# A change to a kernel

A Trainium2 kernel in Tile. Each change is traced through the code before it is run; then its result is given, and at the end why.

## The inputs

From the reference program:

~~~python
D_MODEL = 1024
BATCH = 1
SEQ = 512
DEPTH = 2
N_A = max(1, DEPTH // 2)
N_B = DEPTH - N_A
HGRN_HEADS = 8
HGRN_DK = D_MODEL // HGRN_HEADS
HGRN_DV = D_MODEL // HGRN_HEADS
HGRN_FDIM = HGRN_HEADS * HGRN_DK
HGRN_CHUNK = 16
SB_HEADS = 8
SB_HEAD_DIM = 128
SB_DIM = SB_HEADS * SB_HEAD_DIM
SB_QBLOCK = 128
PEER_HEADS = 4
PEER_NKEYS = 128
PEER_N = PEER_NKEYS * PEER_NKEYS
PEER_DK = 256
PEER_TOPK = 16
PEER_TOKEN_BLOCK = 128
NORM_EPS = 1e-6
DEPTH_2 = 1
H_A = 4
DK_A = 128
DV_A = 128
W_A = H_A * DV_A
CONV_W = 4
CHUNK = 64
H_B = 4
R_KV = 128
DV_B = 128
W_B = H_B * DV_B
H_IDX = 8
D_IDX = 64
TOPK_MAX = 256
Q_BLOCK = 128
N_BUCKETS = 32
MAX_EXACT = 16
MAX_DIST = 128
EPS = 1e-6
SPLITS = (3 * W_A, W_A, H_A, H_A, H_B * R_KV, R_KV, W_B, H_IDX * D_IDX, D_IDX, H_IDX)
SPLIT_OFFSETS = (3072 // 2, 2048, 2052, 2056, 2568, 2696, 3208, 3720, 3784)
D_IN = 3792
_drawn_inputs = setup_inputs
def setup_inputs(seed=0):
    out = dict(first_inputs(seed))
    for name, value in second_inputs(seed + 1).items():
        if name != "x":
            out[name + "_2"] = value
    return out
def setup_inputs(seed=0):
    import zlib
    import numpy as np
    out = dict(_drawn_inputs(seed))
    spreads = {}
    factors = {'norm_mix_g': 5.547,
     'norm_ffn_g': 11.333,
     'hgrn_lb_logits': 3.596,
     'hgrn_onorm_g': 7.281,
     'kv_ada_b': 5.399,
     'kv_norm_g': 7.911,
     'final_norm_g': 2.695,
     'b_ada_2': 4.402,
     'g_gdn_2': 27.914,
     'g_kv_2': 8.0,
     'rel_bias_2': 2.828,
     'g_post_2': 10.834}
    for name, (base, spread) in spreads.items():
        noise = np.random.default_rng([zlib.crc32(name.encode()), seed]).standard_normal(out[name].shape)
        drawn = base * np.exp(spread * noise) if base else spread * noise
        out[name] = __import__('jax').numpy.asarray(drawn.astype(out[name].dtype))
    for name, factor in factors.items():
        out[name] = (out[name] * factor).astype(out[name].dtype)
    return out
~~~

## The kernel

This version passes the check below. Parts that the changes do not touch are left out, as marked.

~~~python
import math
from contextlib import ExitStack
import numpy as np
import concourse.bass as bass
import concourse.tile as tile
from concourse import mybir
from concourse._compat import with_exitstack
F = mybir.dt.float32
BF = mybir.dt.bfloat16
I32 = mybir.dt.int32
U32 = mybir.dt.uint32
AF = mybir.ActivationFunctionType
OP = mybir.AluOpType
AX = mybir.AxisListType
PSUM = bass.MemoryType.PSUM
DRAM = bass.MemoryType.DRAM
D = 1024
KC = 8
NB = 4
EPS = 1e-6
NEG = -1e30
MARK = -3e38
GATHER_BUFS = 8
UNITS = {(0, 0): 188, (0, 2): 226, (1, 0): 222, (1, 2): 373}
PACE = {(0, 0): 1.05, (0, 2): 1.05, (1, 0): 1.05, (1, 2): 1.1}
ADA_PACE = 0.97
ADA_HOLD = 5
W_BUFS = 4
KEEP = {("hgrn_w_in", 8), ("hgrn_w_in", 11), ("kv_w", 0), ("w_in_2", 0)}
ARENA = 15488
PE_SLOTS = {(0, 0): (8, 8), (0, 1): (16, 16), (0, 2): (14, 14), (0, 3): (12, 12),
            (1, 0): (12, 12), (1, 1): (12, 12), (1, 2): (10, 10), (1, 3): (4, 20)}
STAIRS = [(0, 1, 16, 0), (1, 1, 8, 16), (2, 2, 5, 24), (4, 4, 3, 34), (8, 8, 1, 46)]
NCAND = 54
assert all(j < w for i0, n, w, _ in STAIRS for i in range(i0, i0 + n) for j in range(16) if (i + 1) * (j + 1) <= 16)
def constants():
    i = np.arange(128)
    r, c = i[:, None], i[None, :]
    f = lambda m: np.asarray(m, np.float32)
    one = np.ones((128, 128), np.float32)
    parts = [
        ("ident", f(r == c)),
        ("anti", f(r + c == 127)),
        ("ones", one),
        ("ntri", -f(r >= c)),
        ("nones", -one),
        ("before", f(r < c)),
    ]
    same = lambda n: (r // n) == (c // n)
    parts.append(("hg0", f(same(16) & (r <= c))))
    for lv, m in enumerate((16, 32, 64)):
        parts.append((f"hg{lv + 1}", f(same(2 * m) & (r % (2 * m) < m) & (c % (2 * m) >= m))))
    parts.append(("tri64", f(same(64) & (r <= c))))
    parts.append(("same64", f(same(64))))
    for lv, m in enumerate((1, 2, 4, 8, 16, 32)):
        parts.append((f"inv{lv}", f(same(2 * m) & (r % (2 * m) < m) & (c % (2 * m) >= m))))
    parts.append(("negm", np.where(c <= r, 0.0, NEG).astype(np.float32)))
    parts.append(("nafter", np.where(r >= c, NEG, 0.0).astype(np.float32)))
    parts.append(("scan", np.tile(f(np.arange(512) % 16 != 0), (128, 1))))
    parts.append(("iota", np.tile(f(np.arange(16)), (128, 1))))
    first = np.array([o for _, n, w, o in STAIRS for o in range(o, o + n * w, w)])
    parts.append(("first", np.tile(f(first), (128, 1))))
    parts.append(("step", np.tile(f(np.diff(first, prepend=0)), (128, 1))))
    parts = dict(parts)
    at, cols = {}, 0
    order = ["ident", "ones", "iota", "first", "step", "hg0", "hg1", "hg2", "hg3", "scan", "ntri", "nones", "before", "nafter", "anti", "tri64",
             "same64", "inv0", "inv1", "inv2", "inv3", "inv4", "inv5", "negm"]
    for n in order:
        at[n] = (cols, parts[n].shape[1])
        cols += parts[n].shape[1]
    main = np.ascontiguousarray(np.concatenate([parts[n] for n in order], 1))
    n = np.maximum(np.arange(640) - 127, 0)
    nf = np.maximum(n, 1).astype(np.float32)
    large = 16 + (np.log(nf / np.float32(16)) / np.float32(math.log(8.0)) * np.float32(16)).astype(np.int32)
    bucket = np.where(n < 16, n, np.minimum(large, 31))
    onehot = f(np.arange(32)[:, None] == bucket[None, :])
    return main, at, np.ascontiguousarray(onehot)
def interleave(*gens):
    live = list(gens)
    while live:
        for g in list(live):
            try:
                yield next(g)
            except StopIteration:
                live.remove(g)
def run(g):
    for _ in g:
        pass
@with_exitstack
def kernel_body(ctx: ExitStack, tc: tile.TileContext, a, at, out):
    nc = tc.nc
    ctx.enter_context(tc.manual_schedule(engines={mybir.EngineType.SP}))
    sb = ctx.enter_context(tc.tile_pool(name="sb", bufs=1))
    ps = ctx.enter_context(tc.tile_pool(name="ps", bufs=1, space=PSUM))
    dr = ctx.enter_context(tc.tile_pool(name="dr", bufs=1, space=DRAM))
    V, A, T, G, SP = nc.vector, nc.scalar, nc.tensor, nc.gpsimd, nc.sync
    def S(name, shape, dt=F, bufs=1, tag=None):
        return sb.tile(list(shape), dt, name=name, tag=tag or name, bufs=bufs)
    def t2():
        return S("t2", [128, 512], bufs=6)
    def s1(n=1):
        return S("s1", [128, n], bufs=8, tag="s1" if n == 1 else f"s{n}")
    def mmt():
        return ps.tile([128, 512], F, name="mm", bufs=2)
    def axt():
        return ps.tile([128, 512], F, name="ax", bufs=2)
    def pot():
        return ps.tile([128, 512], F, name="po", bufs=2)
    LNEXP, SIGM, GELU = "natural_log_exp_and_others", "sigmoid_and_others", "gelu_and_others"
    SETS = {AF.Exp: LNEXP, AF.Ln: LNEXP, AF.Sigmoid: SIGM, AF.Gelu: GELU}
    table = {"set": None, "load": None, "ops": []}
    after = mybir.DependencyInfo(mybir.DependencyClass.NoSync, mybir.DependencyReason.DATA)
    def act(out_, in_, fn, **kw):
        s = SETS.get(fn)
        if s and table["set"] != s:
            ld = A.preload_act_table_set(s)
            for i in table["ops"]:
                tc.add_manual_dep(ld.ins, i.ins.name, after, reason="table")
            table.update(set=s, load=ld, ops=[])
        i = A.activation(out_, in_, fn, **kw)
        if s:
            tc.add_manual_dep(i.ins, table["load"].ins.name, after, reason="table")
            table["ops"].append(i)
    def mm(o, lhsT, rhs, start=True, stop=True, **kw):
        T.matmul(o, lhsT, rhs, start=start, stop=stop, **kw)
    def tt(o, x, y, op):
        V.tensor_tensor(o, x, y, op=op)
    def ts(o, x, s, op, s2=None, op2=None):
        if op2 is None:
            V.tensor_scalar(o, x, s, None, op0=op)
        else:
            V.tensor_scalar(o, x, s, s2, op0=op, op1=op2)
    def stt(o, x, s, y, op, op2, **kw):
        V.scalar_tensor_tensor(o, x, s, y, op0=op, op1=op2, **kw)
    def four(p):
        return p.rearrange("p (a b) -> p a b", a=4)
    def each(m):
        return m.unsqueeze(1).to_broadcast([128, 4, 128])
    def b3(ap, n):
        return ap.unsqueeze(2).to_broadcast([ap.shape[0], ap.shape[1], n])
    kept = {}
    def piece(name, i):
        if (name, i) in kept:
            return kept[name, i]
        o, n = at["pieces"][name][i]
        if (name, i) not in KEEP:
            t = S("w", [128, KC, 256], bufs=W_BUFS)
        elif (name, i) == ("hgrn_w_in", 8):
            t = AR(50, KC, 256)
        else:
            t = S("keep", [128, KC, 256])
        t = t[:, :, :n]
        if (name, i) in KEEP:
            kept[name, i] = t
        SP.dma_start(t, a[name][o:o + 128 * KC * n].rearrange("(p k n) -> p k n", p=128, k=KC))
        return t
    def pieces_out(name):
        ts_ = []
        for i in range(4):
            t = S("w", [128, KC, 256], bufs=W_BUFS).rearrange("p a b -> p (a b)").rearrange("p (k n) -> p k n", k=4)
            SP.dma_start(t, a[name][i])
            ts_.append([t[:, k] for k in range(4)])
        return ts_
    def halves_out(name):
        ts_ = [[] for _ in range(4)]
        for i in range(4):
            for j in range(2):
                t = S("g", [128, D], bufs=GATHER_BUFS).rearrange("p (k n) -> p k n", k=2)
                SP.dma_start(t, a[name][i][:, 2 * j:2 * j + 2])
                ts_[i] += [t[:, 0], t[:, 1]]
        return ts_
    def out_part(p, ws, half, xT, t0, ks, first=0, last=7):
        for k in ks:
            mm(p, xT[:, k, t0:t0 + 128], ws[2 * (k // 4) + half][k % 4], k == first, k == last)
    arena = S("arena", [128, ARENA])
    def AR(kb, *shape, dt=F):
        o, n = int(kb * 256), int(np.prod(shape))
        assert o + n <= ARENA, (kb, shape)
        v = arena[:, o:o + n]
        if dt != F:
            v = v.bitcast(dt)
        if len(shape) == 2:
            v = v.rearrange("p (a b) -> p a b", a=shape[0])
        elif len(shape) == 3:
            v = v.rearrange("p (a b c) -> p a b c", a=shape[0], b=shape[1])
        return v
    C = {}
    def load_constants(names, dst, q):
        c0 = at[names[0]][0]
        c1 = sum(at[names[-1]])
        q.dma_start(dst[:, :c1 - c0], a["cst"][:, c0:c1])
        for n in names:
            o, w = at[n]
            C[n] = dst[:, o - c0:o - c0 + w]
    eps = S("eps", [128, 1])
    one = S("one", [128, 1])
    H = [S(f"h{b}", [128, D]) for b in range(NB)]
# ... lines 198 to 202 left out
    ident = C["ident"]
    SP.dma_start(H[0], x_rows[0:128])
    vecs = {n: cols[:, o:o + w] for n, (o, w) in at["vecs"].items()}
    def rms(src, n):
        junk = S("junk", [128, D], BF)
        v = S("rms", [128, 4], bufs=4)
        act(junk[:, :n], src, AF.Square, accum_out=v[:, 0:1])
        act(v[:, 1:2], v[:, 0:1], AF.Ln, scale=1.0 / n, bias=eps)
        act(v[:, 2:3], v[:, 1:2], AF.Exp, scale=-0.5)
        return v[:, 2:3]
    def norm_T(src, ga, sh, dst, t0, wide=None):
        r = rms(src, D)
        dg = S("dg" if wide is None else "dgv", [128, 128], bufs=3)
        ts(dg, ident, r, OP.mult)
        yield
        for half in range(2):
# ... lines 219 to 227 left out
    def projT(p, w, c0, n, xT, Tn):
        for k in range(KC):
            mm(p[:n, :Tn], w[:, k, c0:c0 + n], xT[:, k, :Tn], k == 0, k == KC - 1)
    def proj(p, w, n, xT, t0):
        for k in range(KC):
            mm(p[:, :n], xT[:, k, t0:t0 + 128], w[:, k, :n], k == 0, k == KC - 1)
    def add_gated(b, half, p, gate):
        sl = slice(half * 512, half * 512 + 512)
        tmp = t2()
        tt(tmp, p, gate[:, sl], OP.mult)
        tt(H[b][:, sl], H[b][:, sl], tmp, OP.add)
    def residual(w, xT, blks, gate):
        ws = pieces_out(w)
        for i, b in enumerate(blks):
            for half in range(2):
                p = mmt()
                for k in range(0, KC, 4):
                    out_part(p, ws, half, xT, i * 128, range(k, k + 4))
                    yield
                add_gated(b, half, p, gate)
                yield
    loads = [SP]
    def ada(cact, name, i, bias, dst):
        acc = S("acc", [128, D], bufs=2)
# ... lines 252 to 264 left out
    def spread(cols, dst):
        for half in range(2):
            p = axt()
            for j in range(4):
                dg = S("dg", [128, 128], bufs=3)
                ts(dg, ident, cols[:, 4 * half + j:4 * half + j + 1], OP.mult)
                mm(p[:, j * 128:(j + 1) * 128], C["ones"], dg)
            A.copy(dst[:, half * 512:half * 512 + 512], p)
            yield
    mods = {}
    def gain(dst, g, scale):
        stt(dst, scale, 1.0, g, OP.add, OP.mult)
    states = AR(16, 8, 128)
    scm = [AR(20 + 2 * i, 4, 128) for i in range(2)]
    turn = {}
    def rot(name, kb, each, n, *shape):
        i = turn[name] = (turn.get(name, -1) + 1) % n
        return AR(kb + i * each, *shape)
# ... lines 283 to 312 left out
    def hgrn_pair(d, blks, og):
# ... lines 314 to 320 left out
        act(kk, fg, AF.Identity, scale=-1.0, bias=one)
# ... lines 322 to 326 left out
        act(en, cum, AF.Exp, scale=-1.0)
# ... lines 328 to 338 left out
        for lv in range(4):
# ... lines 340 to 343 left out
            if lv:
# ... lines 345 to 353 left out
                tt(nx, ev[:, :, 0], ev[:, :, 1], OP.mult)
                e.append(nx)
            yield
        upd = [i for i, b in enumerate(blks) if b < NB - 1]
        pt = axt()
        for hh in range(2):
            for i in upd:
                T.transpose(pt[:, cs[2 * hh + i]], kx[:, cs[2 * hh + i]], ident)
        kn = cum
        for hh in range(2):
            c = slice(hh * 256, hh * 256 + 128 * len(upd))
            A.copy(kn[:, c], pt[:, c])
        yield
# ... lines 367 to 372 left out
        for i, b in enumerate(blks):
            for hh in range(2):
                h, c = 2 * hp + hh, cs[2 * hh + i]
                mm(po[:, c], vn[:, i, cs[hh]], sc[:, 2 * hh + i], True, b == 0)
                if b:
                    mm(po[:, c], states[:, h, :], qd[:, c], False, True)
                if b == 0:
                    A.copy(states[:, h, :], pu[:, c])
                elif i in upd:
                    stt(states[:, h, :], states[:, h, :], e[3][:, 2 * hh + i:2 * hh + i + 1], pu[:, c], OP.mult, OP.add)
            yield
# ... lines 384 to 387 left out
        yield
        act(rn, p, AF.Ln, scale=1.0 / 128, bias=eps)
        act(rn, rn, AF.Exp, scale=-0.5)
        yield
        tt(sq, po, rn, OP.mult)
        tt(og[:, 2 * hp:2 * hp + 2].rearrange("p a b -> p (a b)"), sq, gs, OP.mult)
        yield
    def hgrn(blks, hT, og, hook=None):
        got = []
        yield from hgrn_proj(0, hT, got)
        if hook:
            load_constants(["hg0", "hg1", "hg2", "hg3", "scan"], AR(40, 1024), SP)
            load_subkeys(0, SP)
            for b in range(2, NB):
                SP.dma_start(H[b], x_rows[b * 128:(b + 1) * 128])
        for hp in range(4):
            now, nxt = got, []
            gens = [hgrn_pair(d, blks, og) for d in now]
            if hp < 3:
                gens.append(hgrn_proj(hp + 1, hT, nxt))
            yield from interleave(*gens)
            got = nxt
            if hook and hp == 2:
                yield from hook()
    def norm_blocks(blks, ga, sh, dst):
        for i, b in enumerate(blks):
            yield from norm_T(H[b], ga, sh, dst, i * 128)
    skT = {}
    def load_subkeys(l, q=A):
        skT[l] = S("skT", [128, 8, 128])
        q.dma_start(skT[l], a["peer_subkeys"][l])
    routed, ready = {}, {}
    def top16(src, w, best, idx):
        V.max(best[:, 0:8], src)
        V.max_index(idx[:, 0:8], best[:, 0:8], src)
        V.match_replace(w, best[:, 0:8], src, MARK)
        V.max(best[:, 8:16], w)
        V.max_index(idx[:, 8:16], best[:, 8:16], w)
    def route_q(l, blks, xTs, qTs, then=None):
        ws = [piece("peer_w_q", 4 * l + q) for q in range(4)]
        for b in blks:
            yield from norm_T(H[b], mods[f"A2{l}"], mods[f"sh2{l}"], xTs[b], 0)
            def half(i):
                p = mmt()
                for j in range(4):
                    projT(p[:, j * 128:(j + 1) * 128], ws[2 * i + j // 2], j % 2 * 128, 128, xTs[b], 128)
                    yield
                A.copy(qTs[b][:, 4 * i:4 * i + 4].rearrange("p a b -> p (a b)"), p)
                ready[l, b] = 2 * i + 2
            yield from half(0)
            if then:
                yield from interleave(half(1), then(b))
            else:
                yield from half(1)
    def natural(xT):
        xn = S("xn", [128, D], bufs=2)
        for half in range(2):
            p = axt()
            for j in range(4):
                T.transpose(p[:, j * 128:(j + 1) * 128], xT[:, 4 * half + j], ident)
            A.copy(xn[:, half * 512:half * 512 + 512], p)
            yield
        return xn
    def route_pick(l, b, qT, xT, kb, m=4):
        s = S("rs", [128, 4, 2, 16])
        si = S("ri", [128, 4, 2, 16], U32)
        sf = S("rf", [128, 4, 2, 16])
        best = S("rb", [128, 4, 16])
        flat_ = S("rl", [128, 4, 16], U32)
        fi, ff, ef = S("rfi", [128, 4, 16], U32), S("rff", [128, 4, 16]), S("ref", [128, 2, 4, 16])
        idx = S("idx", [128, 4, 16], I32, bufs=2)
        gt = S("gt", [128, 4, 16], bufs=2)
        cand = AR(kb, 4, 16, 16)
        cs, up, rw = AR(kb + 5, 4, NCAND), s[:, :, 0], fi.bitcast(F)
        xn = None
        for h0 in range(0, 4, m):
            while ready[l, b] < h0 + m:
                yield
            hs = slice(h0, h0 + m)
            for h1 in range(h0, h0 + m, 2):
                p = axt()
                js = range(2 * min(2, m))
                for j in js:
                    mm(p[:, j * 128:(j + 1) * 128], qT[:, 2 * h1 + j], skT[l][:, 2 * h1 + j])
                yield
                for j in js:
                    w = rot("rw", kb + 4, 0.5, 2, 128)
                    h = h1 + j // 2
                    top16(p[:, j * 128:(j + 1) * 128], w[:, :128], s[:, h, j % 2], si[:, h, j % 2])
                    yield
            for i0, n, wd, o in STAIRS:
                tt(cs[:, hs, o:o + n * wd].rearrange("p h (i j) -> p h i j", i=n),
                   s[:, hs, 0, i0:i0 + n].unsqueeze(3).to_broadcast([128, m, n, wd]),
# ... lines 481 to 490 left out
            def at_picks(x):
                return x[:, hs].unsqueeze(3).to_broadcast([128, m, 16, 16])
            def for_picks(x):
                return x.unsqueeze(2).to_broadcast([128, m, 16, 16])
            oh = cand[:, hs]
            V.tensor_copy(ff[:, hs], flat_[:, hs])
# ... lines 497 to 514 left out
            ts(ex, ex, 2.0, OP.mult, float(l * 16384), OP.add)
            tt(idx[:, hs], ex, ef[:, 1, hs], OP.add)
            yield
            if xn is None:
                xn = yield from natural(xT)
        tt(gt, best, best[:, :, 0:1].to_broadcast([128, 4, 16]), OP.subtract)
        act(gt, gt, AF.Exp)
        yield
        sm = ef[:, 0, :, 0]
        V.tensor_reduce(sm, gt, axis=AX.X, op=OP.add)
        V.reciprocal(sm, sm)
        tt(gt, gt, b3(sm, 16), OP.mult)
        routed[l, b] = (idx.rearrange("p a b -> p (a b)"), gt.rearrange("p a b -> p (a b)"), xn)
        yield
    WAIT = object()
    finished = set()
    def after_peer(l, b):
        while (l, b) not in finished:
            yield WAIT
    u_rows = a["peer_u"].rearrange("l n d -> (l n) d")
    v_rows = a["peer_v"].rearrange("l n d -> (l n) d")
    def gather(rows, idx, e):
        t = S("g", [128, D], bufs=GATHER_BUFS)
        G.indirect_dma_start(out=t, out_offset=None, in_=rows,
                             in_offset=bass.IndirectOffsetOnAxis(ap=idx[:, e:e + 1], axis=0))
        return t
    def peer(l, b, g2):
        idx, gt, xn = routed[l, b]
        npe = PE_SLOTS[l, b]
        on_pe = [((e % 32 + 1) * n) // 32 > (e % 32 * n) // 32 for n in npe for e in range(32)]
        npe = sum(npe)
        hid = S("hid", [128, 64], bufs=2)
        w = S("pw", [128, 64], bufs=2)
        junk = S("junkd", [128, D], BF)
        for e in range(64):
            t = gather(u_rows, idx, e)
            stt(junk, t, 1.0, xn, OP.mult, OP.mult, accum_out=hid[:, e:e + 1])
            if e % 32 == 31:
                g = slice(e - 31, e + 1)
                act(w[:, g], hid[:, g], AF.Gelu)
                tt(w[:, g], w[:, g], gt[:, g], OP.mult)
            yield
        acc = S("acc", [128, D], bufs=2)
        vp = ps.tile([128, D], F, name="vp", bufs=1) if npe else None
        first_d, first_p, left = True, True, npe
        for e in range(64):
            t = gather(v_rows, idx, e)
            if on_pe[e]:
                dg = S("dgv", [128, 128], bufs=3)
                act(dg, ident, AF.Copy, scale=w[:, e:e + 1])
                left -= 1
                for half in range(2):
                    sl = slice(half * 512, half * 512 + 512)
                    mm(vp[:, sl], dg, t[:, sl], first_p, left == 0)
                first_p = False
            elif first_d:
                ts(acc, t, w[:, e:e + 1], OP.mult)
                first_d = False
            else:
                stt(acc, t, w[:, e:e + 1], acc, OP.mult, OP.add)
            yield
        if (l, b) == (1, NB - 1):
            tt(acc, acc, g2, OP.mult)
            tt(H[b], H[b], acc, OP.add)
            tt(acc, vp, g2, OP.mult)
        else:
            if npe:
                tt(acc, acc, vp, OP.add)
            tt(acc, acc, g2, OP.mult)
        tt(H[b], H[b], acc, OP.add)
        finished.add((l, b))
    kT = AR(0, 8, 512)
    vN = AR(16, NB, D)
    def keys_values(blks, hT):
        n = len(blks)
        Tn = 128 * n
        c0 = blks[0] * 128
        for q in range(4):
            w = piece("kv_w", q)
            for jj in range(2):
                p = mmt()
                projT(p, w, jj * 128, 128, hT, Tn)
                A.copy(kT[:, 2 * q + jj, c0:c0 + Tn], p[:, :Tn])
                yield
        for half in range(2):
            ws = [piece("kv_w", 4 + 2 * half + q) for q in range(2)]
            for i, b in enumerate(blks):
                p = mmt()
                for q in range(2):
                    proj(p[:, q * 256:(q + 1) * 256], ws[q], 256, hT, i * 128)
                    yield
                A.copy(vN[:, b, half * 512:half * 512 + 512], p)
                yield
    def queries(blks, hT, qT):
        Tn = 128 * len(blks)
        for q in range(4):
            w = piece("sb_w_q", q)
            for jj in range(2):
                p = mmt()
                projT(p, w, jj * 128, 128, hT, Tn)
                act(qT[:, 2 * q + jj, :Tn], p[:, :Tn], AF.Copy, scale=128 ** -0.5)
                yield
    def stick_head(b, h, q, o):
        n = b + 1
        N = 128 * n
# ... lines 620 to 624 left out
        act(l[:, :N], z[:, :N], AF.Abs)
        act(l[:, :N], l[:, :N], AF.Exp, scale=-1.0)
        act(l[:, :N], l[:, :N], AF.Ln, bias=one)
        yield
        stt(s[:, :N], z[:, :N], 0.0, l[:, :N], OP.max, OP.add)
        tt(s[:, b * 128:N], s[:, b * 128:N], C["before"], OP.mult)
        yield
        mm(z[:, b * 128:N], ident, C["nafter"], False, False, skip_group_check=True)
        for j in range(n):
            mm(z[:, j * 128:(j + 1) * 128], C["ntri"], s[:, j * 128:(j + 1) * 128], False, n == 1,
               skip_group_check=True)
            if j:
                mm(z[:, :j * 128].rearrange("p (j t) -> p j t", t=128), C["nones"],
                   s[:, j * 128:(j + 1) * 128].unsqueeze(1).to_broadcast([128, j, 128]), False, j == n - 1,
                   skip_group_check=True)
        yield
        act(l[:, :N], z[:, :N], AF.Exp)
# ... lines 642 to 647 left out
    def stick(blks, qT, oT):
        for i, b in enumerate(blks):
            for h in range(0, 8, 2):
                c = slice(i * 128, i * 128 + 128)
                yield from interleave(*[stick_head(b, hh, qT[:, hh, c], oT[:, hh, c]) for hh in (h, h + 1)])
    sec = {}
    halo = S("halo", [128, 12, 3])
    gst, ikT, ckn, ckT = AR(0, 4, 128), AR(2, 512), AR(4, NB, 128), AR(6, 512)
    def chain(*makes):
        for m in makes:
            yield from m()
    def flat(t):
        return t.rearrange("p a b -> p (a b)")
    def second_setup():
        for nm, src, n in (("dtb", a["dt_bias_2"][0], 4), ("nea", a["a_log_2"][0], 4), ("gkv", a["g_kv_2"][0], 128)):
# ... lines 663 to 670 left out
        A.dma_start(sec["wuv"], a["w_uv_2"][0].rearrange("h r d -> r h d"))
        t = sec["fg"] = S("fg", [128, D], bufs=2, tag="acc")
        A.dma_start(t, a["final_norm_g"].unsqueeze(0).to_broadcast([128, D]))
        V.memset(gst, 0.0)
# ... lines 675 to 679 left out
        A.dma_start(oh, a["onehot"])
        row = AR(30, 640)[:4]
        for c0, c1 in ((0, 512), (512, 640)):
            p = axt()
            mm(p[:4, :c1 - c0], rel, oh[:, c0:c1])
            A.copy(row[:, c0:c1], p[:4, :c1 - c0])
        yield
        scr = dr.tile([4, 640], F, name="bscr")
        A.dma_start(scr, row)
        R = AR(34, 4, 512)
# ... lines 690 to 699 left out
    def second_norm(b, t0, hT):
        r = rms(H[b], D)
        stt(H[b], H[b], r, sec["fg"], OP.mult, OP.mult)
        yield
        wide = ps.tile([128, D], F, name="vp", bufs=1) if b == NB - 1 else None
        yield from norm_T(H[b], mods["A2nd"], mods["sh2nd"], hT, t0, wide)
    def by_heads(hT, Tn, first):
        m = min(512 // Tn, 4)
        p = None
        for j in range(4):
            if j % 2 == 0:
                w = piece("w_in_2", first + j // 2)
            if j % m == 0:
                p = mmt()
            projT(p[:, j % m * Tn:(j % m + 1) * Tn], w, j % 2 * 128, 128, hT, Tn)
            yield (slice(j + 1 - m, j + 1), p[:, :m * Tn]) if (j + 1) % m == 0 else None
# ... lines 716 to 733 left out
    def second_silu(Tn, cv):
        for j in range(0, 12, 512 // Tn):
            x = flat(cv[:, j:j + 512 // Tn])
            sg = t2()
            act(sg, x, AF.Sigmoid)
            tt(x, x, sg, OP.mult)
        yield
    def second_small(b, t0, hT, d):
        p = mmt()
        proj(p, d["w"], 144, hT, t0)
        nat = d["nat"] = S("nat", [128, 144], bufs=2)
        A.copy(nat, p[:, :144])
        yield
    def second_shared(b, d):
        nat = d["nat"]
        r = rms(nat[:, 0:128], 128)
        stt(ckn[:, b, :], nat[:, 0:128], r, sec["gkv"], OP.mult, OP.mult)
        yield
        p = axt()
        T.transpose(p[:, :128], ckn[:, b, :], ident)
        A.copy(ckT[:, b * 128:b * 128 + 128], p[:, :128])
        yield
    def second_index(c0, Tn, hT, iqT):
        w = piece("w_in_2", 15)
        p = mmt()
        projT(p, w, 0, 128, hT, Tn)
        A.copy(ikT[:, c0:c0 + Tn], p[:, :Tn])
        yield
        for r in by_heads(hT, Tn, 12):
            if r:
                A.copy(flat(iqT[:, r[0]]), r[1])
            yield
    def second_gates(Tn, hT, gz, zbs):
        for dst, at_ in ((gz, 6), (zbs, 10)):
            for r in by_heads(hT, Tn, at_):
                if r:
                    A.copy(flat(dst[:, r[0]]), r[1])
                yield
    def gates_silu(Tn, gz, zbs, last):
        m = 512 // Tn
        two = S("acc", [128, D], bufs=2) if last else None
# ... lines 775 to 784 left out
    def dsa_choose(b, d, iqT):
        N = 128 * (b + 1)
# ... lines 787 to 790 left out
        for h0 in range(0, 8, wide):
            if wide == 2:
                p = ps.tile([128, D], F, name="vp", bufs=1)
# ... lines 794 to 821 left out
    def dsa_attend(b, d, qbT, zbs, mix):
        N = 128 * (b + 1)
# ... lines 824 to 867 left out
        act(l4, l4, AF.Exp, scale=-1.0)
# ... lines 869 to 899 left out
    def gdn(b, d, cv, gz, mix):
# ... lines 901 to 945 left out
        for lv in range(6):
# ... lines 947 to 959 left out
            Y = four(t2())
# ... lines 961 to 975 left out
        act(flat(wT), p, AF.Copy, scale=-1.0)
# ... lines 977 to 1003 left out
        act(sq, p, AF.Ln, scale=1.0 / 128, bias=eps)
        act(sq, sq, AF.Exp, scale=-0.5)
# ... lines 1006 to 1011 left out
    def second_out(b, t0, mix, ws):
        pp = []
        if b == NB - 1:
            v2 = ps.tile([128, D], F, name="vp", bufs=1)
# ... lines 1016 to 1037 left out
        act(r, r, AF.Ln, scale=1.0 / D, bias=eps)
        act(r, r, AF.Exp, scale=-0.5)
# ... lines 1040 to 1045 left out
    left = []
    def second(blks):
# ... lines 1048 to 1055 left out
        def of(t, t0):
            return t[:, :, t0:t0 + 128]
        def small():
            for b, t0, d in each_:
                yield from second_norm(b, t0, hT)
            w = piece("w_in_2", 14)
            for b, t0, d in each_:
                d["w"] = w
                yield from second_small(b, t0, hT, d)
        def index():
            yield from second_index(blks[0] * 128, Tn, hT, iqT)
            for b, t0, d in each_:
                yield from second_shared(b, d)
        def conv():
            yield from second_conv(Tn, hT, cv)
            yield from second_silu(Tn, cv)
        def query():
            for r in by_heads(hT, Tn, 8):
                if r:
                    A.copy(flat(qbT[:, r[0]]), r[1])
                yield
        def gates():
            yield from second_gates(Tn, hT, gz, zbs)
        def silu():
            if n == 1:
                while "inverse" not in ds[0]:
                    yield
            yield from gates_silu(Tn, gz, zbs, blks[0] == NB - 1)
            for d in ds:
                d["gates"] = True
        def delta():
            for b, t0, d in each_:
                yield from gdn(b, d, of(cv, t0), of(gz, t0), of(mix, t0))
        def attend():
            for b, t0, d in each_:
                yield from dsa_attend(b, d, of(qbT, t0), of(zbs, t0), of(mix, t0))
        def choose():
            yield from interleave(*[dsa_choose(b, d, of(iqT, t0)) for b, t0, d in each_])
# ... lines 1094 to 1096 left out
        if n == 2:
            yield from index()
            yield from interleave(choose(), chain(conv, query, gates, silu))
            yield from interleave(delta(), attend())
        else:
            if blks[0] < NB - 1:
                yield from conv()
                yield from interleave(delta(), chain(index, gates, silu, choose, query, attend))
                left.append((blks[0], 0, mix))
                return
            ws = halves_out("w_out_2")
            yield from conv()
            yield from interleave(delta(), chain(index, lambda: interleave(choose(), chain(gates, silu, query)), attend))
        if n == 2:
            ws = pieces_out("w_out_2")
        for b, t0, x in left + [(b, t0, mix) for b, t0, _ in each_]:
            yield from second_out(b, t0, x, ws)
    V.memset(eps, EPS)
# ... lines 1115 to 1125 left out
    mx = s1(8)
    tt(mx, vecs["lb"][:, 0:8], vecs["lb"][:, 8:16], OP.max)
    tt(lb0, vecs["lb"][:, 0:8], mx, OP.subtract)
    tt(lb1, vecs["lb"][:, 8:16], mx, OP.subtract)
# ... lines 1130 to 1135 left out
    def ada_l(l, parts):
        names = ["sh1", "sc1", "g1", "sh2", "sc2", "g2"]
        for p in parts:
            i = names.index(p)
            cols = S(f"m{p}{l}", [128, 8])
            yield from ada(cacts["c"], "ada_w", 6 * l + i, vecs["ada_b"][:, 48 * l + 8 * i:48 * l + 8 * i + 8],
                           cols)
            if p in ("sc1", "sc2"):
                n = f"A{p[2]}{l}"
                g = vecs["norm_mix_g" if p == "sc1" else "norm_ffn_g"][:, 8 * l:8 * l + 8]
                gain(cols, g, cols)
                mods[n] = cols
            mods[f"{p}{l}"] = cols
    def ada_other(w, i, cact, bias, name):
        cols = S("m" + name, [128, 8])
        yield from ada(cact, w, i, bias[:, 8 * i:8 * i + 8], cols)
        mods[name] = cols
    def ada_rest():
        yield from ada_l(0, ["g1", "sh2", "sc2", "g2"])
        yield from ada_l(1, ["sh1", "sc1", "g1", "sh2", "sc2", "g2"])
        for i, name in enumerate(("shkv", "Akv")):
            yield from ada_other("kv_ada_w", i, cacts["c"], vecs["kv_ada_b"], name)
        gain(mods["Akv"], vecs["kv_norm_g"], mods["Akv"])
        for i, name in enumerate(("sh2nd", "A2nd", "gcol")):
            yield from ada_other("w_ada_2", i, cacts["c_2"], vecs["b_ada_2"], name)
        gain(mods["A2nd"], vecs["g_pre"], mods["A2nd"])
        tt(mods["gcol"], mods["gcol"], vecs["g_post"], OP.mult)
        mods["ada"] = True
    def row(tag, name):
        t = S(tag, [128, D], bufs=1)
        yield from spread(mods[name], t)
        mods[name + "row"] = t
    def hgrn_stage(blks, hook=None):
        hT, og = AR(0, KC, 256), AR(8, KC, 256)
        yield from norm_blocks(blks, mods["A10"], mods["sh10"], hT)
        yield from hgrn(blks, hT, og, hook)
    def hgrn_end(blks):
        yield from residual("hgrn_w_out", AR(8, KC, 256), blks, mods["g10row"])
    def queries_of(l, blks, kx, kq, then=None):
        xTs = {b: AR(kx + 4 * i, KC, 128) for i, b in enumerate(blks)}
        qTs = {b: AR(kq + 4 * i, KC, 128) for i, b in enumerate(blks)}
        yield from route_q(l, blks, xTs, qTs, then)
    def pick(l, b, kq, kx, kb, m=4):
        i = b % 2
        yield from route_pick(l, b, AR(kq + 4 * i, KC, 128), AR(kx + 4 * i, KC, 128), kb, m)
    def stick_stage(blks):
        hT, qT = AR(32, KC, 256), AR(40, KC, 256)
        yield from norm_blocks(blks, mods["Akv"], mods["shkv"], hT)
        yield from keys_values(blks, hT)
        yield from norm_blocks(blks, mods["A11"], mods["sh11"], hT)
        yield from queries(blks, hT, qT)
        yield from stick(blks, qT, qT)
        yield from residual("sb_w_out", qT, blks, mods["g11row"])
    def stick_setup():
        load_constants(["ntri", "nones", "before", "nafter"], AR(48, 512), A)
        yield
    def subkeys(l):
        load_subkeys(l)
        yield
    def merge(main, side, total, pace):
        n = 256
        count = done = 0
        for _ in main:
            done += 1
            want = min(done * pace / n, 1.0) * total
            while side and count < want:
                step = next(side, side)
                if step is side:
                    side = None
                elif step is WAIT:
                    break
                else:
                    count += 1
        run(side or ())
    def prologue(rest):
        def until(name):
            while name not in mods:
                next(rest)
        early = {}
        def begin():
            ws = pieces_out("hgrn_w_out")
            loads.append(A)
            v2 = ps.tile([128, D], F, name="vp", bufs=1)
            early.update(ws=ws, p=[v2[:, 0:512], v2[:, 512:1024], mmt(), mmt()])
            for i in range(4):
                out_part(early["p"][i], ws, i % 2, AR(8, KC, 256), i // 2 * 128, range(6))
                yield
        yield from hgrn_stage([0, 1], begin)
        until("g10")
        yield from row("g1row", "g10")
        for i in range(4):
            out_part(early["p"][i], early["ws"], i % 2, AR(8, KC, 256), i // 2 * 128, (6, 7))
            add_gated(i // 2, i % 2, early["p"][i], mods["g10row"])
            yield
        until("A20")
        yield from queries_of(0, [0, 1], 0, 8, lambda b: pick(0, b, 8, 0, 44, 1 if b == 0 else 4))
        until("g20")
        yield from row("g2row", "g20")
    run(ada_l(0, ["sh1", "sc1"]))
    rest = ada_rest()
    steps = 0
    for _ in prologue(rest):
        steps += 1
        for _ in range(int(max(steps - ADA_HOLD, 0) * ADA_PACE) - int(max(steps - 1 - ADA_HOLD, 0) * ADA_PACE)):
            next(rest, None)
    run(rest)
    beside = {
        (0, 0): [lambda: hgrn_stage([2, 3]), lambda: hgrn_end([2, 3]), lambda: queries_of(0, [2, 3], 0, 8),
                 lambda: pick(0, 2, 8, 0, 44), lambda: pick(0, 3, 8, 0, 44)],
        (0, 2): [stick_setup, lambda: row("g1row", "g11"), lambda: stick_stage([0, 1]), lambda: subkeys(1),
                 lambda: queries_of(1, [0, 1], 32, 40), lambda: pick(1, 0, 40, 32, 50), lambda: pick(1, 1, 40, 32, 50)],
        (1, 0): [lambda: stick_stage([2, 3]), lambda: queries_of(1, [2, 3], 32, 40),
                 lambda: pick(1, 2, 40, 32, 50), lambda: pick(1, 3, 40, 32, 50)],
        (1, 2): [second_setup, lambda: row("g1row", "gcol"), lambda: second([0, 1]), lambda: after_peer(1, 2), lambda: second([2])],
    }
    for l in range(2):
        for b in (0, 2):
            if b == 0 and l == 1:
                run(row("g2row", "g21"))
            g2 = mods[f"g2{l}row"]
            main = chain(lambda: peer(l, b, g2), lambda: peer(l, b + 1, g2))
            merge(main, chain(*beside[l, b]), UNITS[l, b], PACE[l, b])
    run(second([3]))
PIECES = {n: [(c, c + 256) for c in range(0, w, 256)] for n, w in (
    ("hgrn_w_in", 4096), ("kv_w", 2 * D), ("sb_w_q", D), ("peer_w_q", D))}
PIECES["w_in_2"] = [(c, c + 256) for c in (0, 256, 512, 768, 1024, 1280, 1536, 1792, 2056, 2312, 2696, 2952, 3208, 3464)]
PIECES["w_in_2"] += [(2568, 2696, 2048, 2056, 3784, 3792), (3720, 3784, 3720, 3784)]
def lay(inputs):
    v = {n: np.asarray(x) for n, x in inputs.items()}
    at = {"pieces": {}, "vecs": {}}
    for n, cuts in PIECES.items():
        parts, o = [], 0
        at["pieces"][n] = []
        for w in v[n].reshape(-1, D, v[n].shape[-1]):
            for cs in cuts:
                t = np.concatenate([w[:, c0:c1] for c0, c1 in zip(cs[::2], cs[1::2])], 1)
                parts.append(t.reshape(KC, 128, -1).transpose(1, 0, 2).reshape(-1))
                at["pieces"][n].append((o, t.shape[1]))
                o += parts[-1].size
        v[n] = np.concatenate(parts)
    for n in ("ada_w", "kv_ada_w", "w_ada_2"):
        w = v[n].reshape(-1, D, v[n].shape[-1] // D, D)
        v[n] = w.transpose(0, 2, 1, 3).reshape(-1, D, D)
    for n in ("hgrn_w_out", "sb_w_out", "w_out_2"):
# ... lines 1280 to 1282 left out
    for n, src in (("c", "c"), ("c_2", "c_2"), ("norm_mix_g", "norm_mix_g"), ("lb", "hgrn_lb_logits"),
                   ("onorm", "hgrn_onorm_g"), ("norm_ffn_g", "norm_ffn_g"), ("kv_ada_b", "kv_ada_b"),
                   ("kv_norm_g", "kv_norm_g"), ("b_ada_2", "b_ada_2"), ("g_pre", "g_pre_2"), ("ada_b", "ada_b"),
                   ("g_post", "g_post_2"), ("conv", "conv_w_2"), ("g_gdn", "g_gdn_2")):
        cols.append(v.pop(src).reshape(-1, 128).T)
        at["vecs"][n] = (o, cols[-1].shape[1])
        o += cols[-1].shape[1]
    v["vec"] = np.concatenate(cols, 1)
    at["ncols"] = o
    v["cst"], places, v["onehot"] = constants()
    at.update(places)
    return v, at
def build(nc, inputs):
    v, at = lay(inputs)
    arrays = {}
    args = {}
    for name, x in v.items():
        x = arrays[f"in_{name}_dram"] = np.ascontiguousarray(x)
        args[name] = nc.dram_tensor(f"in_{name}_dram", x.shape, mybir.dt.from_np(x.dtype), kind="ExternalInput").ap()
    out = nc.dram_tensor("out_0_dram", (1, 512, D), F, kind="ExternalOutput").ap()
    with tile.TileContext(nc, schedule_with_timeline_sim=True) as tc:
        kernel_body(tc, args, at, out)
    return arrays
def kernel(**inputs):
    import concourse.bacc as bacc
    from concourse.bass_utils import run_bass_kernel_spmd
    nc = bacc.Bacc("TRN2", target_bir_lowering=False, num_devices=1)
    arrays = build(nc, inputs)
    r = run_bass_kernel_spmd(nc, [arrays], core_ids=[0])
    return r.results[0]["out_0_dram"]
~~~

## The check

Each version is built for the chip and then run in the instruction-level simulator with its race detector on. The run must end, and the outputs must be finite and agree with the reference within bounds. A version can fail by a data race, a semaphore race, a deadlock, NaN or inf, wrong values, a read of memory that it has not written, or a refusal by the build. The simulator fills memory that was never written with NaN and refuses most reads of bytes that still belong to an earlier tile. Tile gives a tile its slot at its first write; tiles of one tag take their slots in the order in which the code first writes them, while other ready work may be reordered; a deadlock over slots is found when the kernel is built. The race detector takes semaphore waits and drains, with what follows from them, as order. Queue order serves between TensorE's matmuls and transposes, except in the row-tile case below; on another engine it does not order a compute instruction's write after an earlier compute instruction's read, whatever the distance. It also counts as data races, when nothing orders them, two engines on one PSUM bank and 32-partition quadrant, reads included; two matmuls from different row tiles of one tiling mode into one bank and quadrant; and two Pool instructions in which different Q7 cores both read or both write the same 16 partitions, the cores being counted from each operand's start partition. A wait on an engine's compute instruction covers its earlier compute instructions. Most reads of SBUF or PSUM bytes last written under another tensor's name are refused, padding included.

## Change 1, to the kernel above

~~~diff
--- before.py
+++ after.py
@@ -20,16 +20,15 @@
 EPS = 1e-6
 NEG = -1e30
 MARK = -3e38
-GATHER_BUFS = 8
-UNITS = {(0, 0): 188, (0, 2): 226, (1, 0): 222, (1, 2): 373}
-PACE = {(0, 0): 1.05, (0, 2): 1.05, (1, 0): 1.05, (1, 2): 1.1}
+GATHER_BUFS = 11
+GATHER_US = 1.30
+MB_US = 2.45
+LAG = 12.0
 ADA_PACE = 0.97
 ADA_HOLD = 5
 W_BUFS = 4
 KEEP = {("hgrn_w_in", 8), ("hgrn_w_in", 11), ("kv_w", 0), ("w_in_2", 0)}
 ARENA = 15488
-PE_SLOTS = {(0, 0): (8, 8), (0, 1): (16, 16), (0, 2): (14, 14), (0, 3): (12, 12),
-            (1, 0): (12, 12), (1, 1): (12, 12), (1, 2): (10, 10), (1, 3): (4, 20)}
 STAIRS = [(0, 1, 16, 0), (1, 1, 8, 16), (2, 2, 5, 24), (4, 4, 3, 34), (8, 8, 1, 46)]
 NCAND = 54
 assert all(j < w for i0, n, w, _ in STAIRS for i in range(i0, i0 + n) for j in range(16) if (i + 1) * (j + 1) <= 16)
@@ -86,6 +85,29 @@
 def run(g):
     for _ in g:
         pass
+def width(x):
+    return int(np.prod(x.shape[1:])) if hasattr(x, "shape") else 0
+class Timed:
+    def __init__(self, eng, name, clk):
+        self.eng, self.name, self.clk = eng, name, clk
+    def __getattr__(self, op):
+        f = getattr(self.eng, op)
+        def call(*args, **kw):
+            ops = [x for x in list(args) + list(kw.values()) if hasattr(x, "shape")]
+            n = max([width(x) for x in ops], default=0)
+            if op == "dma_start":
+                self.clk["DMA"] += MB_US * n * ops[0].shape[0] / 262144
+            elif op == "indirect_dma_start":
+                self.clk["DMA"] += GATHER_US
+            elif self.name == "PE":
+                n = width(ops[0])
+                self.clk["PE"] += 0.16 if op == "transpose" or kw.get("is_transpose") else 2 * max(0.115, n * 8.4e-4)
+            elif self.name == "DVE":
+                self.clk["DVE"] += 0.15 + n * (2.1e-3 if op == "tensor_tensor_scan" else 1.04e-3)
+            else:
+                self.clk["ACT"] += 1.28 if op == "preload_act_table_set" else 0.3 + n * 8e-4
+            return f(*args, **kw)
+        return call
 @with_exitstack
 def kernel_body(ctx: ExitStack, tc: tile.TileContext, a, at, out):
     nc = tc.nc
@@ -93,7 +115,9 @@
     sb = ctx.enter_context(tc.tile_pool(name="sb", bufs=1))
     ps = ctx.enter_context(tc.tile_pool(name="ps", bufs=1, space=PSUM))
     dr = ctx.enter_context(tc.tile_pool(name="dr", bufs=1, space=DRAM))
-    V, A, T, G, SP = nc.vector, nc.scalar, nc.tensor, nc.gpsimd, nc.sync
+    clk = {"PE": 0.0, "DVE": 0.0, "ACT": 0.0, "DMA": 0.0}
+    V, A, T, G, SP = (Timed(e, n, clk) for e, n in (
+        (nc.vector, "DVE"), (nc.scalar, "ACT"), (nc.tensor, "PE"), (nc.gpsimd, "POOL"), (nc.sync, "SP")))
     def S(name, shape, dt=F, bufs=1, tag=None):
         return sb.tile(list(shape), dt, name=name, tag=tag or name, bufs=bufs)
     def t2():
@@ -455,8 +479,8 @@
         best = S("rb", [128, 4, 16])
         flat_ = S("rl", [128, 4, 16], U32)
         fi, ff, ef = S("rfi", [128, 4, 16], U32), S("rff", [128, 4, 16]), S("ref", [128, 2, 4, 16])
-        idx = S("idx", [128, 4, 16], I32, bufs=2)
-        gt = S("gt", [128, 4, 16], bufs=2)
+        idx = S("idx", [128, 4, 16], I32, bufs=4)
+        gt = S("gt", [128, 4, 16], bufs=4)
         cand = AR(kb, 4, 16, 16)
         cs, up, rw = AR(kb + 5, 4, NCAND), s[:, :, 0], fi.bitcast(F)
         xn = None
@@ -540,48 +564,51 @@
         return t
     def peer(l, b, g2):
         idx, gt, xn = routed[l, b]
-        npe = PE_SLOTS[l, b]
-        on_pe = [((e % 32 + 1) * n) // 32 > (e % 32 * n) // 32 for n in npe for e in range(32)]
-        npe = sum(npe)
         hid = S("hid", [128, 64], bufs=2)
         w = S("pw", [128, 64], bufs=2)
         junk = S("junkd", [128, D], BF)
-        for e in range(64):
+        acc = S("acc", [128, D], bufs=2)
+        vT = ps.tile([128, D], F, name="vp", bufs=1)
+        begun = []
+        def fold(y, last=False):
+            for j in range(8):
+                c = slice(j * 128, j * 128 + 128)
+                T.matmul(vT[:, c], y[:, c], ident, start=not begun and j % 4 == 0, stop=last and j % 4 == 3,
+                         is_transpose=True, skip_group_check=True)
+            begun.append(True)
+        def u_slot(e):
             t = gather(u_rows, idx, e)
             stt(junk, t, 1.0, xn, OP.mult, OP.mult, accum_out=hid[:, e:e + 1])
             if e % 32 == 31:
                 g = slice(e - 31, e + 1)
                 act(w[:, g], hid[:, g], AF.Gelu)
                 tt(w[:, g], w[:, g], gt[:, g], OP.mult)
-            yield
-        acc = S("acc", [128, D], bufs=2)
-        vp = ps.tile([128, D], F, name="vp", bufs=1) if npe else None
-        first_d, first_p, left = True, True, npe
-        for e in range(64):
+        def v_slot(e):
             t = gather(v_rows, idx, e)
-            if on_pe[e]:
-                dg = S("dgv", [128, 128], bufs=3)
-                act(dg, ident, AF.Copy, scale=w[:, e:e + 1])
-                left -= 1
-                for half in range(2):
-                    sl = slice(half * 512, half * 512 + 512)
-                    mm(vp[:, sl], dg, t[:, sl], first_p, left == 0)
-                first_p = False
-            elif first_d:
+            if e == 0:
                 ts(acc, t, w[:, e:e + 1], OP.mult)
-                first_d = False
+            elif max(clk["PE"], clk["ACT"]) <= clk["DVE"]:
+                act(t, t, AF.Copy, scale=w[:, e:e + 1])
+                fold(t)
             else:
                 stt(acc, t, w[:, e:e + 1], acc, OP.mult, OP.add)
-            yield
-        if (l, b) == (1, NB - 1):
-            tt(acc, acc, g2, OP.mult)
-            tt(H[b], H[b], acc, OP.add)
-            tt(acc, vp, g2, OP.mult)
-        else:
-            if npe:
-                tt(acc, acc, vp, OP.add)
-            tt(acc, acc, g2, OP.mult)
-        tt(H[b], H[b], acc, OP.add)
+        for e in range(96):
+            if e < 64:
+                u_slot(e)
+                yield
+            if e >= 32:
+                v_slot(e - 32)
+                yield
+        fold(acc, True)
+        for j in range(8):
+            c = slice(j * 128, j * 128 + 128)
+            act(acc[:, c], vT[:, c], AF.Copy, scale=g2[:, j:j + 1])
+        for half in range(2):
+            sl = slice(half * 512, half * 512 + 512)
+            p = mmt()
+            for j in range(4):
+                T.transpose(p[:, j * 128:(j + 1) * 128], acc[:, half * 512 + j * 128:half * 512 + (j + 1) * 128], ident)
+            tt(H[b][:, sl], H[b][:, sl], p, OP.add)
         finished.add((l, b))
     kT = AR(0, 8, 512)
     vN = AR(16, NB, D)
@@ -1192,20 +1219,16 @@
     def subkeys(l):
         load_subkeys(l)
         yield
-    def merge(main, side, total, pace):
-        n = 256
-        count = done = 0
+    def merge(main, side):
         for _ in main:
-            done += 1
-            want = min(done * pace / n, 1.0) * total
-            while side and count < want:
+            for e in ("PE", "DVE", "ACT"):
+                clk[e] = max(clk[e], clk["DMA"] - LAG)
+            while side and max(clk["PE"], clk["DVE"], clk["ACT"]) < clk["DMA"]:
                 step = next(side, side)
                 if step is side:
                     side = None
                 elif step is WAIT:
                     break
-                else:
-                    count += 1
         run(side or ())
     def prologue(rest):
         def until(name):
@@ -1230,7 +1253,6 @@
         until("A20")
         yield from queries_of(0, [0, 1], 0, 8, lambda b: pick(0, b, 8, 0, 44, 1 if b == 0 else 4))
         until("g20")
-        yield from row("g2row", "g20")
     run(ada_l(0, ["sh1", "sc1"]))
     rest = ada_rest()
     steps = 0
@@ -1239,6 +1261,7 @@
         for _ in range(int(max(steps - ADA_HOLD, 0) * ADA_PACE) - int(max(steps - 1 - ADA_HOLD, 0) * ADA_PACE)):
             next(rest, None)
     run(rest)
+    clk.update(dict.fromkeys(clk, 0.0))
     beside = {
         (0, 0): [lambda: hgrn_stage([2, 3]), lambda: hgrn_end([2, 3]), lambda: queries_of(0, [2, 3], 0, 8),
                  lambda: pick(0, 2, 8, 0, 44), lambda: pick(0, 3, 8, 0, 44)],
@@ -1250,11 +1273,9 @@
     }
     for l in range(2):
         for b in (0, 2):
-            if b == 0 and l == 1:
-                run(row("g2row", "g21"))
-            g2 = mods[f"g2{l}row"]
+            g2 = mods[f"g2{l}"]
             main = chain(lambda: peer(l, b, g2), lambda: peer(l, b + 1, g2))
-            merge(main, chain(*beside[l, b]), UNITS[l, b], PACE[l, b])
+            merge(main, chain(*beside[l, b]))
     run(second([3]))
 PIECES = {n: [(c, c + 256) for c in range(0, w, 256)] for n, w in (
     ("hgrn_w_in", 4096), ("kv_w", 2 * D), ("sb_w_q", D), ("peer_w_q", D))}
@@ -1306,7 +1327,7 @@
 def kernel(**inputs):
     import concourse.bacc as bacc
     from concourse.bass_utils import run_bass_kernel_spmd
-    nc = bacc.Bacc("TRN2", target_bir_lowering=False, num_devices=1)
+    nc = bacc.Bacc("TRN2", target_bir_lowering=False, num_devices=1, dynamic_dma_scratch_size=4096)
     arrays = build(nc, inputs)
     r = run_bass_kernel_spmd(nc, [arrays], core_ids=[0])
     return r.results[0]["out_0_dram"]
~~~

### Trace

1. The hunks in order.
   - Constants: `GATHER_BUFS` goes from 8 to 11; `UNITS`, `PACE` and `PE_SLOTS` go; clock constants arrive.
   - `width`/`Timed`: each engine handle is wrapped and adds estimated time to `clk`.
   - `route_pick`: `idx` and `gt` go from 2 to 4 slots.
   - `peer`: u and v slots are staggered by 32. `vT` (tag `vp`, 2 banks) receives transposes, `acc` is reused, `g2` is columns [128,8], and two `mmt()` tiles close it.
   - `merge`: paced by `clk`.
   - `row("g2row", …)` goes in both places; `clk` is reset.
   - `kernel`: `dynamic_dma_scratch_size=4096`.

2. `Timed`: does it alter an instruction? `call` ends `return f(*args, **kw)`, so `ld.ins` and `i.ins` in `act` still exist. `ops[0]` is the destination for printed positional calls, and `indirect_dma_start` never indexes `ops`. `width` of a 1-D shape is 1. Handles passed as `q` are used through `dma_start` in the printed lines. Uses in left-out lines are not judged. Only Python time estimates are added.

3. Space. `g` gains 3 x 4096 = 12288 bytes per partition; `idx` and `gt` gain 2 x 256 each, 1024 bytes. `g2row` gives back 4096 and the scratch 16384 - 4096 = 12288. The net is -3072 bytes. PSUM is mm 2 + ax 2 + po 2 + vp 2 = 8 banks, as before. Is 4096 bytes of scratch too small for a gather? One gather names 128 rows. The Trainium skill's DMA page puts the rings on 16-partition groups with 16-byte descriptors: 16 x 4096 / 16 = 4096 entries per group, above the 128 or so that one gather needs. The builder's own split of the scratch is not printed, so some risk stays.

4. Indices in `peer`.
   - Trips e = 0..31: only `u_slot`. At e = 31 Gelu writes `w[:, 0:32]`.
   - e = 32: `u_slot(32)`, `v_slot(0)`, which reads `w[:, 0:1]` and writes all of `acc` through `ts`.
   - e = 63: `u_slot(63)` writes `w[:, 32:64]`, then `v_slot(31)`.
   - e = 64: `v_slot(32)` reads `w[:, 32]`, already written. e = 95: `v_slot(63)`.

   Every `w` column precedes its reader, and `acc` is written before each `stt`.

5. `fold`: do the flags keep the sums? `vT` is 1024 fp32, two banks; j = 0..3 fall in bank 0 and j = 4..7 in bank 1. In the first fold j = 0 and j = 4 carry `start=True`; j = 1..3 find cleared bits on their own columns and overwrite. Later folds have `start=False` everywhere, find bits set and add. The last fold alone has stop at j = 3 and j = 7. If no slot chose the PE, `fold(acc, True)` still starts both banks. Does a transpose accumulate at all? The Trainium skill's PSUM page says a transpose of 1- or 2-byte elements never accumulates, but `t`, `acc`, `ident` and `vT` are all fp32, and there it reports that an fp32 transpose set the bits. It does not state outright that an fp32 transpose adds. A matmul without `first_mm` adds where the bit is set, and fp32 transposes are not in the exception. The sum closes by that rule with some uncertainty. Output and input dtypes agree.

6. Layout of the result. `vT[:, c]` is y[:, c] transposed: partition = feature within chunk j, column = token. `act(acc[:, c], vT[:, c], AF.Copy, scale=g2[:, j:j + 1])` therefore needs feature j*128+p at column j, partition p. `spread` lays `cols[:, 4*half+j]` along columns of chunk 4*half+j, so that is the layout. Four transposes per half return [token, feature], and `tt(H[b][:, sl], H[b][:, sl], p, OP.add)` has one PSUM input. Block (1, 3) gets the same sum. The values match the old formula.

7. Overwrites. `act(t, t, AF.Copy, …)` scales in place on ACT, then PE reads `t`, then the slot returns to a gather. `acc` is overwritten by ACT after PE reads it in the last fold. Both are tracked tile accesses, and semaphores are generated for them. The transposes start at partition 0 over full height, so there is one row tile. ACT's reads of `vT` follow PE's writes as dependencies.

8. `g2` columns. `mods["g20"]` and `mods["g21"]` come from `ada_l`, with tags `mg20` and `mg21` of one allocation each. `run(rest)` completes them before the loop, and `until("g20")` stays. No printed line reads `g20row` or `g21row` now.

9. Deadlock over `vp`, one slot. `vT` opens near trip 33, while the second Gelu comes at trip 63. `act` ties each table load behind all earlier ops of the previous set. If a side generator asked for `vp` between them and an Exp depended on it, Gelu would wait on that Exp and `vT` on Gelu. Which side code asks for `vp`? `second_norm` and `second_out` do so under `b == NB - 1`, reached only in `second([3])` after all peers; `begin` runs in the prologue. `dsa_choose` asks under `wide == 2`, and the line setting `wide` is left out. Printed lines show no cycle there; the point remains open.

10. Deadlock over `xn`, two slots. `natural` for pick (l,2) waits for `peer(l,0)`'s last u read and holds `ax` meanwhile, which can delay pick (l,3)'s scores and its Exp. Does the last u read wait for that Exp? u slots use `g` tiles freed by v slots, which need the first Gelu. The Exp would have to be traced before that Gelu at trip 31, with nearly the whole side already issued. `clk["DMA"]` has then grown by about 42 us plus weight loads since this `merge` began, so the pace makes that remote. If it is traced between trips 31 and 63, it waits on u 63, which does not need the second Gelu. For pick (l,3) the Exp does not depend on `natural`. With four `idx` and `gt` slots, those no longer wait on a peer.

11. Other tags. `acc` holds `fg` and one peer's tile in (1, 2), which fits two. The closing `mmt()` pair may follow open side tiles. `halves_out` takes 8 of 11 `g` slots after the peers. `merge` breaks on `WAIT`, `finished` is set by `peer(1, 2)`, and `run(side or ())` empties the rest, so tracing ends.

12. Weighing. No fault is established. The riskiest new access is the accumulating fp32 transpose into `vT`, closed by `start=not begun and j % 4 == 0` together with the bit rule; the staggered Gelu beside an open `vp` comes second, as a deadlock, and the smaller scratch third. The forecast is a pass.

Verdict before the run: it passes the check (chance of passing: 74 in 100).

### Result

The version passed the check. It also gave the right result on a Trainium2 chip.

## Why change 1 passed

A near version deadlocked:

~~~text
DeadlockException: Deadlock detected!
Tile w_5416 (needed by I-5417, InstDMACopy from kernel.py::109) is waiting for a slot of tag 'w' (without tag= or offset=, a tile's tag is its name) of pool 'sb' (bufs=4); all of that tag's slots are held by w_5308, w_5335, w_5372, w_5414.
Tile gt_4194 (needed by I-4643, InstTensorTensor from kernel.py::109) is waiting for a slot of tag 'gt' (without tag= or offset=, a tile's tag is its name) of pool 'sb' (bufs=2); all of that tag's slots are held by gt_1902, gt_3678.
[cut]
~~~

From that version to this one:

~~~diff
--- before.py
+++ after.py
@@ -21,5 +21,5 @@
 NEG = -1e30
 MARK = -3e38
-GATHER_BUFS = 12
+GATHER_BUFS = 11
 GATHER_US = 1.30
 MB_US = 2.45
@@ -480,6 +480,6 @@
         flat_ = S("rl", [128, 4, 16], U32)
         fi, ff, ef = S("rfi", [128, 4, 16], U32), S("rff", [128, 4, 16]), S("ref", [128, 2, 4, 16])
-        idx = S("idx", [128, 4, 16], I32, bufs=2)
-        gt = S("gt", [128, 4, 16], bufs=2)
+        idx = S("idx", [128, 4, 16], I32, bufs=4)
+        gt = S("gt", [128, 4, 16], bufs=4)
         cand = AR(kb, 4, 16, 16)
         cs, up, rw = AR(kb + 5, 4, NCAND), s[:, :, 0], fi.bitcast(F)
~~~

The place most likely to break is the `gt` slot. A peer's last read of `gt` is `tt(w[:, g], w[:, g], gt[:, g], OP.mult)` after its second Gelu, now at yield 95 of 128 (64 before). `route_pick` writes a new `gt` with `tt(gt, best, ..., OP.subtract)` and then runs an Exp on it. `act` adds dependencies so that a Gelu table load follows every earlier-traced Exp. With two slots, a third pick traced before peer (0, 0)'s second Gelu, or a fourth before peer (0, 1)'s, closes a cycle: new `gt` waits for the old one's last read, that read for the Gelu, the Gelu's load for the pick's Exp, and the Exp for the new `gt`.

The near version's message fits: `gt_4194` waits at `I-4643`, an InstTensorTensor, with both slots held by `gt_1902` and `gt_3678`. The message does not say whose these are. Tiles and instructions seem to share one count (`w_5416`, `I-5417`), and the gaps of 1776 and 516 suggest blocks (0, 1) and (0, 2) as holders and (0, 3) as the waiter, since `hgrn_stage([2, 3])` and its queries lie between picks (0, 1) and (0, 2). The `w` wait is likely downstream, and the rest is cut.

With `gt = S("gt", [128, 4, 16], bufs=4)`, and `idx` likewise, pick n reuses the slot of pick n-4. That block's peer was traced wholly in an earlier `merge`, so no Gelu traced later than the pick's Exp holds the slot. The rule comes from the code and the slot rule. In the passing kernel, two slots were protected by `UNITS` and `PACE`, which held side work near 50 of 188 units at peer (0, 0)'s second Gelu and near 148 at peer (0, 1)'s.

The trace in hindsight. Step 10 decided it, with step 9's account of table loads, but it gave `gt` one sentence and did not trace the cycle that two slots form. Step 10 is false in "those no longer wait on a peer": eight picks share four slots, so picks five to eight do wait on a peer's last read, each one traced in an earlier `merge`. The other recomputed numbers hold: -3072 bytes net, 8 banks, 41.6 us for 32 gathers.

Step 9 left `dsa_choose` open because `wide` is not printed, step 3 left the scratch split open, and step 5 left the adding fp32 transpose open. The build settles the first, and the right result on the chip settles the other two for this run. Step 10's `xn` pacing was called remote rather than closed; no deadlock was found.

To carry over. When interleaving moves a tile's last read later, check whether a new tile of that tag can be traced before that read, and whether an activation-table dependency makes the read wait on the new tile's own user. Count slots so that the one reused belongs to a block whose readers are already traced.
